# Modulated backbone block: gated convolution, bidirectional recurrence, projection, convolutional feed-forward

A Trainium2 kernel in Tile, and a series of changes to it. Each change is traced through the code, then its result is given.

The kernel normalises 512 token rows, transposes them, modulates them by vectors derived from `c`, and keeps the result as a high and a low part in `Ahi` and `Alo`, so that each product is three matmuls in `mm3`. Weights come in the order of `queue`: a DMA into a `raw` tile, then a scalar-engine copy and a subtraction that fill a `whi`/`wlo` pair, four slots per tag. The recurrent loop over eight blocks puts gate matmuls on PE, tanh and exp on the scalar engine and scans on the vector engine, while the generator `conv31` hands out steps of the 31-tap convolution through `fill`. PSUM is split into two `cv` banks, two two-bank `mm2` tiles and two `mm1` banks. Semaphores follow from the tracked reads and writes of each tile, and a slot passes on when all accesses of its earlier tile are done.

## The inputs

The reference program's inputs, by name, type and shape:

~~~text
x: float32 [1, 512, 1024]
c: float32 [1, 1024]
ctx: float32 [1, 256, 1024]
c_ctx: float32 [1024]
w_ada: float32 [1, 1024, 6144]
b_ada: float32 [1, 6144]
g_pre_mix: float32 [1, 1024]
g_post_mix: float32 [1, 1024]
g_pre_ffn: float32 [1, 1024]
g_post_ffn: float32 [1, 1024]
w_in: float32 [1, 1024, 6144]
dw_conv: float32 [1, 31, 1024]
ln_conv_g: float32 [1, 1024]
ln_conv_b: float32 [1, 1024]
w_proj_conv: float32 [1, 1024, 1024]
lru_conv_w: float32 [1, 4, 1024]
lru_conv_b: float32 [1, 1024]
w_rgate: float32 [1, 2, 16, 64, 64]
b_rgate: float32 [1, 2, 1024]
w_igate: float32 [1, 2, 16, 64, 64]
b_igate: float32 [1, 2, 1024]
lru_lambda: float32 [1, 2, 1024]
w_proj_lru: float32 [1, 1024, 1024]
w_out: float32 [1, 1024, 1024]
w_up: float32 [1, 1024, 5120]
dw_ffn: float32 [1, 3, 3, 5120]
w_down: float32 [1, 2560, 1024]
~~~

## The kernel

This version passes the check below. Parts that the changes do not touch are left out, as marked.

~~~python
from contextlib import ExitStack
import concourse.bass as bass
import concourse.tile as tile
from concourse import mybir
from concourse._compat import with_exitstack
from concourse.masks import make_identity
F32 = mybir.dt.float32
F32R = mybir.dt.float32r
AF = mybir.ActivationFunctionType
ALU = mybir.AluOpType
PSUM = bass.MemoryType.PSUM
D = 1024
NB = 8
T = 512
TC = 256
TA = T + TC
TP = TC + 6
FW = 20
GW = 64
GH = T // GW
EPS = 1e-6
_COLS = [("b_ada", 48), ("g_pre_mix", 8), ("g_post_mix", 8), ("g_pre_ffn", 8), ("g_post_ffn", 8),
         ("ln_g", 8), ("ln_b", 8), ("lru_b", 8), ("b_r", 16), ("b_i", 16), ("lam", 16), ("c", 8), ("c_ctx", 8),
         ("lru_w", 32), ("dw31", 248), ("dw9", 360)]
_OFF = {}
# ... lines 26 to 29 left out
NP = _n
@with_exitstack
def backbone_kernel(es: ExitStack, tc: tile.TileContext, x, ctxt, par, wadq, wada, win, wgate, wpc, wpl, wout,
                    wup, wdn, out):
    nc = tc.nc
    V, S, G, PE = nc.vector, nc.scalar, nc.gpsimd, nc.tensor
    es.enter_context(tc.manual_schedule())
    const = es.enter_context(tc.tile_pool(name="const", bufs=1))
    ring = es.enter_context(tc.tile_pool(name="ring", bufs=1))
    tmp = es.enter_context(tc.tile_pool(name="tmp", bufs=4))
    st = es.enter_context(tc.tile_pool(name="st", bufs=4))
    pa = es.enter_context(tc.tile_pool(name="pa", bufs=1))
    pd = es.enter_context(tc.tile_pool(name="pd", bufs=1))
    es_g = ExitStack()
    pg = es_g.enter_context(tc.tile_pool(name="pg", bufs=1))
    ps_cv = es.enter_context(tc.tile_pool(name="ps_cv", bufs=2, space=PSUM))
    ps_mm = es.enter_context(tc.tile_pool(name="ps_mm", bufs=2, space=PSUM))
    P = const.tile([128, NP], F32, name="P")
    NS = _OFF["lru_w"][0]
    nc.sync.dma_start(out=P[:, 0:NS], in_=par[:, 0:NS])
    def col(name, i=0, n=None):
        o, w = _OFF[name]
        return P[:, o + i:o + (w if n is None else i + n)]
    idn = const.tile([128, 128], F32, name="idn")
    make_identity(nc, idn)
    ones = const.tile([128, 128], F32, name="ones")
    G.memset(ones, 1.0)
    def flat(t):
        return t.rearrange("p a b -> p (a b)") if len(t.shape) == 3 else t
    def mm2(name):
        return ps_mm.tile([128, 1024], F32, tag="mm2", name=name)
    def mm1(name):
        return ps_mm.tile([128, 512], F32, tag="mm1", name=name)
    turn = [0]
    def mm_any(name):
        turn[0] += 1
        return mm1(name) if turn[0] % 2 else mm2(name)[:, 0:512]
    def cv_tile(name):
        return ps_cv.tile([128, 512], F32, tag="cv", name=name)
    def t_tile(name):
        return tmp.tile([128, 512], F32, tag="t", name=name)
    seq, index, raws, ready, pos = [], {}, {}, {}, {"dma": 0, "cvt": 0}
    def queue(key, src, shape, dst=None, raw=False, eng=G):
        index[key] = len(seq)
        seq.append((src, shape, dst, raw, eng))
    def dma_to(i):
        while pos["dma"] < min(len(seq), i + 1):
            n = pos["dma"]
            src, shape = seq[n][:2]
            if n < 5:
                raws[n] = pq.tile([128] + shape, F32, tag="wa", bufs=10, name="raw")
            else:
                raws[n] = ring.tile([128] + shape, F32, tag="raw", bufs=3, name="raw")
            nc.sync.dma_start(out=raws[n], in_=src)
            pos["dma"] += 1
    def cvt_to(i):
        while pos["cvt"] < min(len(seq), i + 1):
            n = pos["cvt"]
            dma_to(n)
            _, shape, dst, raw, eng = seq[n]
            if raw:
                ready[n] = raws.pop(n)
            else:
                if dst is None:
                    hl = (ring.tile([128] + shape, F32R, tag="whi", bufs=4, name="whi"),
                          ring.tile([128] + shape, F32R, tag="wlo", bufs=4, name="wlo"))
                else:
                    hl = dst()
                t = raws.pop(n)
                S.activation(out=flat(hl[0]), in_=flat(t), func=AF.Copy)
                eng.tensor_sub(flat(hl[1]), flat(t), flat(hl[0]))
                ready[n] = hl
            pos["cvt"] += 1
    def W(key, look=2, ahead=2):
        i = index[key]
        cvt_to(i + look)
        dma_to(i + look + ahead)
        return ready[i]
    def mm3(o, lh, ll, rh, rl, first, last):
        PE.matmul(o, lh, rh, start=first, stop=False)
        PE.matmul(o, lh, rl, start=False, stop=False)
        PE.matmul(o, ll, rh, start=False, stop=last)
    def split(src, hi, lo, eng=None):
        S.activation(out=hi, in_=src, func=AF.Copy)
        (eng or V).tensor_sub(lo, src, hi)
    def block(ps, w, rh, rl, ks=range(NB)):
        hi, lo = w
        for k in ks:
            mm3(ps, hi[:, k, :], lo[:, k, :], rh[:, k, :], rl[:, k, :], k == 0, k == NB - 1)
    def rstd_of(ss, name):
        sd = st.tile([128, 1], F32, tag="sd", name="sd" + name)
        S.activation(out=sd, in_=ss, func=AF.Sqrt, scale=1.0 / D, bias=EPS)
        r = st.tile([128, 1], F32, tag="rs", name="rs" + name)
        V.reciprocal(r, sd)
        return r
    es_x = ExitStack()
    plx = es_x.enter_context(tc.tile_pool(name="plx", bufs=1, side="right", reuse_waits="tile"))
    es_r = ExitStack()
    ph = es_r.enter_context(tc.tile_pool(name="ph", bufs=1, side="right", reuse_waits="tile"))
    es_q = ExitStack()
    pq = es_q.enter_context(tc.tile_pool(name="pq", bufs=1, side="right", reuse_waits="tile"))
    xs = pg.tile([128, 4, D], F32, tag="g", name="xs")
    xnT = pd.tile([128, NB, T], F32, tag="d", name="xnT")
    Ahi = pa.tile([128, NB, T], F32R, name="Ahi")
    Alo = pa.tile([128, NB, T], F32R, name="Alo")
    chi = ph.tile([128, NB, TP], F32R, name="chi")
    clo = ph.tile([128, NB, TP], F32R, name="clo")
# ... lines 137 to 139 left out
    w0h = ph.tile([128, NB, 128], F32R, name="w0h")
    w0l = ph.tile([128, NB, 128], F32R, name="w0l")
    def gate_dst():
        return tuple(ph.tile([128, 4, 128], F32R, tag=f"gw{n}", bufs=2, name=f"gw{n}") for n in "hl")
# ... lines 144 to 168 left out
    for b in range(NB):
        if b + 1 < NB:
            queue(("gb", b + 1), win[41 + b], wb)
        queue(("yb", b), wpl[b], wb)
    for b in range(2, NB):
        queue(("ga", b), win[32 + b], wb)
    for b in range(NB):
        queue(("ya", b), wpc[b], wb)
        if 1 < b:
            queue(("wo", b - 2), wout[128 * b - 256:128 * b - 128, :], [D], lambda b=b: wo_dst(b - 2), eng=V)
    for k in (6, 7):
        queue(("wo", k), wout[128 * k:128 * k + 128, :], [D], lambda k=k: wo_dst(k))
    for i in range(FW):
        for s in range(2):
# ... lines 183 to 186 left out
    def norm_a(src_rows, slot, junk):
        if src_rows is not None:
            nc.sync.dma_start(out=slot, in_=src_rows)
        ss = st.tile([128, 1], F32, tag="ss", name="ss")
        S.activation(out=junk, in_=slot if len(junk.shape) == 2 else slot.rearrange("p (a b) -> p a b", b=junk.shape[2]),
                     func=AF.Square, accum_out=ss)
        r = rstd_of(ss, "x")
        V.tensor_scalar(out=slot, in0=slot, scalar1=r, scalar2=None, op0=ALU.mult)
    def norm_b(slot, dst):
        for h in range(2):
            ps = cv_tile("tp_ps")
            for k in range(4):
                PE.transpose(ps[:, 128 * k:128 * k + 128], slot[:, 512 * h + 128 * k:512 * h + 128 * k + 128], idn)
            o, i = dst[:, 4 * h:4 * h + 4, :], ps.rearrange("p (k t) -> p k t", k=4)
            if h:
                S.activation(out=o, in_=i, func=AF.Copy)
            else:
                V.tensor_copy(o, i)
    sT = const.tile([128, NB, 32], F32, name="sT")
    G.memset(sT, 0.0)
    for v, nm in ((0, "c"), (1, "c_ctx")):
        S.activation(out=sT[:, :, v:v + 1], in_=col(nm).unsqueeze(2), func=AF.Silu)
    adl = const.tile([128, 48], F32, name="adl")
    adc = const.tile([128, 16], F32, name="adc")
    ggb = const.tile([128, D], F32, name="ggb")
    gsl = const.tile([128, 8], F32, name="gsl")
    gsc = const.tile([128, 8], F32, name="gsc")
    wq = {}
    def ada_load(q):
        for k2 in range(4):
            wq[q, k2] = pq.tile([128, 2, 512], F32, tag="wa", bufs=10, name="wa")
            nc.sync.dma_start(out=wq[q, k2], in_=wadq[q, :, 2 * k2:2 * k2 + 2, :])
    adp = {}
    def ada_mm(q, k2s=range(4)):
# ... lines 221 to 234 left out
    def ada_h(q):
# ... lines 236 to 239 left out
        for v, dst, gs in ((0, adl, gsl), (1, adc, gsc)):
            V.tensor_add(dst[:, 0:16].rearrange("p (m b) -> p m b", m=2)[:, :, 2 * q:2 * q + 2], tv[:, :, :, v],
                         col("b_ada", 0, 16).rearrange("p (m b) -> p m b", m=2)[:, :, 2 * q:2 * q + 2])
            V.scalar_tensor_tensor(out=gs[:, 2 * q:2 * q + 2], in0=dst[:, 8 + 2 * q:10 + 2 * q], scalar=1.0,
                                   in1=col("g_pre_mix", 2 * q, 2), op0=ALU.add, op1=ALU.mult)
            if v == 0:
                hs = []
                for k in (2 * q, 2 * q + 1):
                    h = t_tile("h")
                    V.tensor_scalar(out=h, in0=xnT[:, k, :], scalar1=gsl[:, k:k + 1], scalar2=adl[:, k:k + 1],
                                    op0=ALU.mult, op1=ALU.add)
                    hs.append(h)
                for k, h in zip((2 * q, 2 * q + 1), hs):
                    split(h, Ahi[:, k, :], Alo[:, k, :])
    def ada_pe(ks, ws, o, first, last):
        for n, (k, w) in enumerate(zip(ks, ws)):
            for j in range(4):
                PE.matmul(o[32 * j:32 * j + 32, :], sT[:, k, :], w[:, 256 * j:256 * j + 256],
                          start=first and n == 0, stop=last and n == len(ws) - 1)
    def ada_cols(m, src, big=None):
        if src is None:
            big = cv_tile("ada_cp") if big is None else big
            src = big[:, 0:256]
            for j in range(4):
                PE.matmul(src[32 * j:32 * j + 32, :], ones[:, 0:32], ggb[:, 256 * j:256 * j + 256], start=True, stop=True)
        R = src
        if big is not None:
            R = t_tile("R2")[:, 0:256]
            V.tensor_copy(R, src)
        def rest(big=big):
            tp = big[:, 256:512]
            for q in range(2):
                PE.transpose(tp[:, 128 * q:128 * q + 128], R[:, 128 * q:128 * q + 128], idn)
            V.tensor_add(adl[:, 8 * m:8 * m + 8].rearrange("p (j q) -> p j q", q=2),
                         tp.rearrange("p (q j v) -> p j q v", q=2, j=4)[:, :, :, 0],
                         col("b_ada", 8 * m, 8).rearrange("p (j q) -> p j q", q=2))
        return rest
    def spread(o, cols, n):
        for i in range(n):
            PE.matmul(o[:, 128 * i:128 * i + 128], cols[:, i:i + 1].broadcast_to([128, 128]), idn, start=True, stop=True)
    def ada_rows(m, gain, dst, big=None):
        cl = adl[:, 8 * m:8 * m + 8]
        V.tensor_mul(cl, cl, col(gain))
        def rest(ns=(0, 1)):
            for n in ns:
                ps = cv_tile("row_ps") if big is None else big
                spread(ps, cl[:, 4 * n:4 * n + 4], 4)
                S.activation(out=dst[:, 512 * n:512 * n + 512], in_=ps, func=AF.Copy)
        return rest
    def warm(ps, n):
        for _ in range(n):
            PE.matmul(ps[:, 0:128], ones, ones, start=True, stop=True)
    psA, psC = mm2("xr_ps"), mm2("vg_ps")
    for t in range(4):
        norm_a(x[128 * t:128 * t + 128, :], xs[:, t, :], flat(Alo[:, 2 * t:2 * t + 2, :]))
    ada_load(0)
    warm(psA, 20)
    for t in range(4):
        norm_b(xs[:, t, :], xnT[:, :, 128 * t:128 * t + 128])
        ada_mm(0, (t,))
    glu = pg.tile([128, NB, T + 30], F32, tag="g", name="glu")
# ... lines 301 to 303 left out
    def gate_act(ps):
        t = t_tile("tg")
        S.activation(out=t, in_=ps, func=AF.Tanh, scale=0.5)
        return t
    def gate_mul(t, ps, dst):
        V.scalar_tensor_tensor(out=dst, in0=t, scalar=1.0, in1=ps, op0=ALU.add, op1=ALU.mult)
    def glu_mul(t, ps, b):
        gate_mul(t, ps, glu[:, b, 15:15 + T])
        n_glu[0] = b + 1
# ... lines 313 to 315 left out
    def firsts(bl, qs):
        for q in qs:
            for n in bl:
                key, ps = first[n]
                block(ps, ready[index[key]], Ahi, Alo, (2 * q, 2 * q + 1))
    def decay_exp():
        lam, e, w = col("lam"), P[:, _OFF["c"][0]:_OFF["c"][0] + 16], nshalf
        S.activation(out=e, in_=lam, func=AF.Abs)
        S.activation(out=e, in_=e, func=AF.Exp, scale=-1.0)
        G.tensor_scalar(out=w, in0=e, scalar1=2.0, scalar2=None, op0=ALU.add)
    def decay_rates():
        lam, e, w, z2 = col("lam"), P[:, _OFF["c"][0]:_OFF["c"][0] + 16], nshalf, shalf
        V.reciprocal(w, w)
        G.tensor_mul(w, w, e)
        G.tensor_mul(z2, w, w)
        terms = [1.0 / (2 * i + 1) for i in range(9)]
        G.tensor_scalar(out=y, in0=z2, scalar1=terms[8], scalar2=terms[7], op0=ALU.mult, op1=ALU.add)
        for i in range(6, -1, -1):
            G.tensor_mul(y, y, z2)
# ... lines 335 to 342 left out
    shalf = const.tile([128, 16], F32, name="shalf")
    nshalf = const.tile([128, 16], F32, name="nshalf")
    y = const.tile([128, 16], F32, name="y")
# ... lines 346 to 352 left out
    xc_tok = [pq.tile([128, D], F32, tag="wa", bufs=10, name="xc_tok") for _ in range(2)]
# ... lines 354 to 374 left out
    pre = st.tile([128, 1], F32, tag="sd", name="pre")
    decay_exp()
    wa = [pq.tile([128, D], F32, tag="wa", bufs=10, name="wa2") for _ in range(NB)]
# ... lines 378 to 381 left out
    def ctx_t(g, t):
        tps[g, t] = cv_tile("tc_ps")
        for k in range(4):
            PE.transpose(tps[g, t][:, 128 * k:128 * k + 128], xc_tok[t][:, 512 * g + 128 * k:512 * g + 128 * k + 128], idn)
    def ctx_h(g, p):
        h = t_tile("h").rearrange("p (a t) -> p a t", a=2)
        for a in range(2):
            for t in range(2):
                k = 4 * g + 2 * p + a
                S.activation(out=h[:, a, 128 * t:128 * t + 128],
                             in_=tps[g, t][:, 256 * p + 128 * a:256 * p + 128 * a + 128], func=AF.Identity,
                             scale=gsc[:, k:k + 1], bias=adc[:, k:k + 1])
        k = 4 * g + 2 * p
        split(h, chi[:, k:k + 2, 3:3 + TC], clo[:, k:k + 2, 3:3 + TC])
    ctx_t(0, 0)
    decay_rates()
# ... lines 398 to 405 left out
    ctx_t(1, 1)
    cvt_to(5)
    ctx_h(1, 0)
    ctx_h(1, 1)
    firsts((0, 3, 4), (3,))
    tb = gate_act(psB[0])
    cvt_to(7)
    tcc = gate_act(psC[:, 512:1024])
    block(psA[:, T:T + TP], ready[0], chi, clo)
    big = cv_tile("ada_cp")
    ada_pe(range(NB), wa, big[:, 0:256], True, True)
    glu_mul(tb, psB[1], 0)
    glu_mul(tcc, psC[:, 0:512], 1)
    ps1 = mm2("xr_ps")
    psg = mm1("g_ps")
    rest = ada_cols(2, big[:, 0:256], big)
    w = W(("g", 2), 2, 2)
    block(psg, w, Ahi, Alo, range(2))
    rest()
    block(psg, w, Ahi, Alo, range(2, NB))
    block(ps1[:, 0:T], W(("xr", 1), 1, 2), Ahi, Alo)
    es_q.close()
    pl = es_r.enter_context(tc.tile_pool(name="pl", bufs=2, side="right", reuse_waits="tile"))
    pge = es_r.enter_context(tc.tile_pool(name="pge", bufs=3, side="right", reuse_waits="tile"))
    lacc = [None]
    def conv31():
        for b0 in range(0, NB, 2):
            while n_glu[0] < b0 + 2 or b0 == 6 and off["k"] < 2 * n_off:
                yield False
            cv = {}
            for b in (b0, b0 + 1):
                cv[b] = cv_tile("cv31")
                if b0 == 6:
                    V.scalar_tensor_tensor(out=cv[b], in0=glu[:, b, 15:15 + T], scalar=col("dw31", 31 * b + 15, 1),
                                           in1=off["acc"][:, 512 * b - 3072:512 * b - 2560], op0=ALU.mult, op1=ALU.add)
                else:
                    V.tensor_scalar(out=cv[b], in0=glu[:, b, 15:15 + T], scalar1=col("dw31", 31 * b + 15, 1),
                                    scalar2=None, op0=ALU.mult)
                yield True
            for k in [i for i in range(1, 31 - n_off * (b0 == 6)) if i != 15] + [0]:
                for b in (b0, b0 + 1):
                    V.scalar_tensor_tensor(out=cv[b] if k else glu[:, b, 0:T], in0=glu[:, b, k:k + T],
                                           scalar=col("dw31", 31 * b + k, 1), in1=cv[b], op0=ALU.mult, op1=ALU.add)
                    yield True
            if b0 == 2:
                lacc[0] = st.tile([128, T], F32, tag="lnacc", bufs=1, name="lnsum")
                G.tensor_add(lacc[0], glu[:, 0, 0:T], glu[:, 1, 0:T])
            elif b0:
                ln_add(b0 - 2)
        ln_add(NB - 2)
    def ln_add(b0):
        for b in (b0, b0 + 1):
            G.tensor_add(lacc[0], lacc[0], glu[:, b, 0:T])
    n_off = 2
    off = {"k": 0}
    def offload(n):
        for _ in range(min(n, 2 * n_off - off["k"])):
            k, b = 30 - off["k"] // 2, 6 + off["k"] % 2
            sc = col("dw31", 31 * b + k, 1)
            a = off["acc"][:, 512 * b - 3072:512 * b - 2560]
            o = a if k == 30 else off["prod"][:, 512 * b - 3072:512 * b - 2560]
            S.activation(out=o, in_=glu[:, b, k:k + T], func=AF.Copy, scale=sc)
            if k != 30:
                G.tensor_add(a, a, o)
            off["k"] += 1
    rec = pd.tile([128, NB, T], F32, tag="d", name="rec")
    filler = conv31()
    def fill(n):
        for _ in range(n):
            if not next(filler, False):
                return
    xcs, lru, was = {}, {}, {}
    def xr_act(b, ps):
        xw = plx.tile([128, 771], F32, tag="xw", name="xw")
        S.activation(out=xw, in_=ps[:, 0:771], func=AF.Identity, scale=col("lru_w", 4 * b + 1, 1),
                     bias=col("lru_b", b, 1))
        return xw
    def xr_post(b, ps, xw, n=1):
        lw = [col("lru_w", 4 * b + k, 1) for k in range(4)]
        V.scalar_tensor_tensor(out=xw[:, 1:771], in0=ps[:, 0:770], scalar=lw[0], in1=xw[:, 1:771], op0=ALU.mult, op1=ALU.add)
        fill(n)
        V.scalar_tensor_tensor(out=xw, in0=ps[:, 1:772], scalar=lw[2], in1=xw, op0=ALU.mult, op1=ALU.add)
        fill(n)
        xc = pl.tile([128, TA], F32, tag="xc", name="xc")
        for o, w in ((0, T), (T, TC)):
            i = o + 3 * (o > 0)
            V.scalar_tensor_tensor(out=xc[:, o:o + w], in0=ps[:, i + 2:i + 2 + w], scalar=lw[3], in1=xw[:, i:i + w],
                                   op0=ALU.mult, op1=ALU.add)
        xcs[b] = xc
    def xc_split(b):
        xh = pl.tile([128, TA], F32R, tag="xh", bufs=1, name="xh")
        xl = pl.tile([128, TA], F32R, tag="xl", bufs=1, name="xl")
        split(xcs[b], xh, xl, G)
        xcs[b] = (xcs[b], xh, xl)
    def gate_mm(b, d, q):
        _, xh, xl = xcs[b]
        gh, gl = ready[index["gate", b]]
        ps = mm2("gate_ps")
        for a0, a1 in ((0, T), (T, TA)):
            mm3(ps[:, a0:a1], gh[:, 2 * d + q, :], gl[:, 2 * d + q, :], xh[:, a0:a1], xl[:, a0:a1], True, True)
        lru[b, d, q] = ps[:, 0:TA]
        return ps
    def gate_tanh(b, d, q):
        i = 16 * q + 8 * d + b
        S.activation(out=lru[b, d, q], in_=lru[b, d, q], func=AF.Tanh, scale=0.5, bias=hb[:, i:i + 1])
    def r_act(b, d):
        gate_tanh(b, d, 0)
        i = 8 * d + b
        tr = lru[b, d, 0]
        a = pl.tile([128, TA], F32, tag="a", bufs=3, name="a")
        S.activation(out=a, in_=tr, func=AF.Exp, scale=nshalf[:, i:i + 1], bias=nshalf[:, i:i + 1])
        S.activation(out=tr, in_=tr, func=AF.Tanh, scale=shalf[:, i:i + 1], bias=shalf[:, i:i + 1])
        e2 = pl.tile([128, TA], F32, tag="e2", name="e2")
        S.activation(out=e2, in_=a, func=AF.Square)
        lru[b, d] = (a, e2)
    def r_dve(b, d):
        e2 = lru[b, d][1]
        V.scalar_tensor_tensor(out=e2, in0=e2, scalar=1.0, in1=lru[b, d, 0], op0=ALU.add, op1=ALU.mult)
    def i_dve(b, d):
        u = pl.tile([128, TA], F32, tag="u", name="u")
        V.scalar_tensor_tensor(out=u, in0=lru[b, d, 1], scalar=1.0, in1=xcs[b][0], op0=ALU.add, op1=ALU.mult)
        lru[b, d, 1] = u
    def scans_act(b):
        for d in range(2):
            e2 = lru[b, d][1]
            S.activation(out=e2, in_=e2, func=AF.Sqrt, scale=0.25)
        if b < NB - 1:
            S.activation(out=pre, in_=ones[:, 0:1], func=AF.Tanh)
    def scans_mul(b):
        for d in range(2):
            (V if b == 7 else (V, G)[d]).tensor_mul(lru[b, d, 1], lru[b, d, 1], lru[b, d][1])
    def scans(b):
        (a0, _), (a1, _) = lru[b, 0], lru[b, 1]
        u0, u1 = lru[b, 0, 1], lru[b, 1, 1]
        hc = pl.tile([128, TC], F32, tag="hc", name="hc")
        V.tensor_tensor_scan(hc, a0[:, T:TA], u0[:, T:TA], 0.0, ALU.mult, ALU.add)
        V.tensor_tensor_scan(rec[:, b, :], a0[:, 0:T], u0[:, 0:T], hc[:, TC - 1:TC], ALU.mult, ALU.add)
        V.tensor_tensor_scan(u1[:, TA - 1::-1], a1[:, TA - 1::-1], u1[:, TA - 1::-1], 0.0, ALU.mult, ALU.add)
        (V if b == 7 else G).tensor_add(rec[:, b, :], rec[:, b, :], u1[:, 0:T])
    gts = {}
    def gt_block(b):
        gts[b] = mm2("gt_ps")[:, 0:512] if b > 6 else mm1("gt_ps")
        block(gts[b], W(("gt", b)), Ahi, Alo)
    def gt_copy(b):
        t = plx.tile([128, 771], F32, tag="xw", name="ge")[:, 0:T] if b == 4 else t_tile("ge")
        S.activation(out=t, in_=gts[b], func=AF.Copy)
        gts[b] = t
    def gt_act(b):
        t = gts[b] if b < 5 else pge.tile([128, T], F32, tag="ge", bufs=3, name="ge")
        S.activation(out=t, in_=gts[b], func=AF.Gelu_apprx_tanh)
        gts[b] = t
    def gt_post(bs):
        for b in bs:
            V.tensor_mul(gts[b], gts[b], rec[:, b, :])
        for b in bs:
            split(gts[b], rgh[:, b, :], rgl[:, b, :], G if b % 3 == 2 else V)
    xr_post(0, psA, xr_act(0, psA), 0)
    xc_split(0)
    tg = gate_act(psg)
    for b in range(1, NB + 1):
        last = b == NB
        if last:
            gt_block(3)
            gt_copy(3)
        else:
# ... lines 571 to 573 left out
            else:
                ps = mm2("xr_ps")
                block(ps[:, 0:T], w, Ahi, Alo)
        if b >= 2:
            scans_act(b - 2)
        if not last:
            block(ps[:, T:T + TP], w, chi, clo)
        fill(8 if last else 4)
        if b >= 2:
            scans_mul(b - 2)
        W(("gate", b - 1))
        gate_mm(b - 1, 0, 0)
        if not last:
            xw = xr_act(b, ps)
        r_act(b - 1, 0)
        if b + 1 < NB:
            psv = mm1("v_ps")
            block(psv, W(("v", b + 1)), Ahi, Alo)
        else:
            gt_block(1 if b < NB else 4)
            gt_copy(1 if b < NB else 4)
        fill(0 if last else 4)
        if not last:
            xr_post(b, ps, xw, 0)
            xc_new = xcs.pop(b)
        r_dve(b - 1, 0)
        if b >= 2:
            scans(b - 2)
        fill(6 if last else 2)
        gate_mm(b - 1, 0, 1)
        if last:
            gt_block(5)
        gate_mm(b - 1, 1, 0)
        gate_tanh(b - 1, 0, 1)
        r_act(b - 1, 1)
        i_dve(b - 1, 0)
        if b + 1 < NB:
            glu_mul(tg, psv, b + 1)
        if b + 2 < NB:
            psg = mm1("g_ps")
            block(psg, W(("g", b + 2)), Ahi, Alo)
        else:
            gt_block((0, 2, 6)[b - 6])
            if not last:
                gt_copy((0, 2)[b - 6])
        fill(3)
        r_dve(b - 1, 1)
        fill(3)
        gate_mm(b - 1, 1, 1)
        gate_tanh(b - 1, 1, 1)
        if not last:
            xcs[b] = xc_new
            xc_split(b)
# ... lines 627 to 630 left out
    gt_block(7)
    scans_mul(7)
    scans(7)
    for b in range(NB):
        gt_act(b)
    es_r.close()
    es_o = ExitStack()
    pw1 = es_o.enter_context(tc.tile_pool(name="pw1", bufs=1, side="right", reuse_waits="tile"))
    es_s = ExitStack()
    prs = es_s.enter_context(tc.tile_pool(name="prs", bufs=1, side="right", reuse_waits="tile"))
    psa = es_s.enter_context(tc.tile_pool(name="psa", bufs=1, side="right", reuse_waits="tile"))
    rgh = prs.tile([128, NB, T], F32R, tag="h", name="rgh")
    rgl = prs.tile([128, NB, T], F32R, tag="l", name="rgl")
    off["acc"] = pw1.tile([128, D], F32, tag="wo2h", name="off_acc")
    off["prod"] = pw1.tile([128, D], F32, tag="wo2l", name="off_prod")
    sa = psa.tile([128, NB, T], F32, name="sa")
    gap = {}
    def ga_mm(b, ks=range(NB), look=2):
        if b not in gap:
            gap[b] = mm_any("ga_ps"), W(("ga", b), look)
        block(*gap[b], Ahi, Alo, ks)
    def ga_act(b):
        S.activation(out=sa[:, b, :], in_=gap[b][0], func=AF.Tanh, scale=0.5)
    turn[0] = 1
    ga_mm(0)
    ga_mm(1, look=1)
    cvt_to(index["gb", 1])
    gt_post(range(NB))
    cvt_to(index["yb", 0])
    yb = pd.tile([128, NB, T], F32, tag="d", name="yb")
    for b in (0, 1):
        ga_act(b)
    offload(4)
    for b in range(-1, NB):
        if b + 1 < NB:
            psg = mm_any("gb_ps")
            block(psg, W(("gb", b + 1)), Ahi, Alo)
            tn = gate_act(psg)
        if b < 0:
            t = tn
            continue
        fill(8 if b else 20)
        offload(2)
        ps = mm_any("yb_ps")
        block(ps, W(("yb", b)), rgh, rgl)
        gate_mul(t, ps, yb[:, b, :])
        t = tn
        fill(7)
        offload(2)
    gs2 = const.tile([128, 8], F32, name="gs2")
    wk = [(2, k) for k in range(NB)] + [(1, k) for k in range(NB)]
    def ada_dma(n):
        was[n] = pw1.tile([128, D], F32, tag=f"wo{n // 2 % 2}{'hl'[n % 2]}", name="wa")
        nc.sync.dma_start(out=was[n], in_=wada[wk[n][0], :, wk[n][1], :])
    def ada4(g):
        ns = range(4 * g, 4 * g + 4)
        ada_pe([wk[n][1] for n in ns], [was[n] for n in ns], acc4[:, 0:256], g % 2 == 0, g % 2 == 1)
        if g < 3:
            for n in ns:
                ada_dma(n + 4)
    for n in range(4):
        ada_dma(n)
    for b in (2, 3):
        ga_mm(b, range(NB if b < 3 else 4))
        fill(7)
    ga_act(2)
    fill(1000)
    mean, acc4 = cv_tile("mean"), cv_tile("ada_cp")
    PE.matmul(mean, ones, lacc[0], start=True, stop=True)
    ga_mm(3, range(4, NB))
    ga_mm(4, look=1)
    ga_mm(5, range(4), look=0)
    sq = prs.tile([128, NB, T], F32, tag="l", name="sq")
    for b in range(NB):
        u = glu[:, b, 0:T]
        V.scalar_tensor_tensor(out=u, in0=mean, scalar=-1.0 / D, in1=u, op0=ALU.mult, op1=ALU.add)
        S.activation(out=sq[:, b, :], in_=u, func=AF.Square)
        if b == 3:
            ga_act(3)
        if b in (3, 5):
            G.tensor_add(sq[:, 1, :], sq[:, 1, :], sq[:, b, :])
        if b > 2 and b % 2:
            V.tensor_add(sq[:, 0, :], sq[:, 0, :], sq[:, b - 1, :])
    V.tensor_add(sq[:, 1, :], sq[:, 1, :], sq[:, 7, :])
    V.tensor_add(sq[:, 0, :], sq[:, 0, :], sq[:, 1, :])
    cvt_to(index["ga", 6])
    ada4(0)
    big = cv_tile("var")
    for t in range(4):
        PE.matmul(big[:, t:t + 1], sq[:, 0, 128 * t:128 * t + 128], ones[:, 0:1], start=True, stop=True)
    ga_mm(5, range(4, 6))
    rv = st.tile([128, 4], F32, tag="rv", bufs=1, name="rv")
    S.activation(out=rv, in_=big[:, 0:4], func=AF.Sqrt, scale=1.0 / D, bias=EPS)
    V.reciprocal(rv, rv)
    spread(big, rv, 4)
    rl = big
    ga_mm(5, range(6, NB))
    ada4(1)
    rest4 = ada_cols(4, acc4[:, 0:256], acc4)
    ga_mm(6, look=1)
    ga_act(4)
    ga_act(5)
    slh = prs.tile([128, NB, T], F32R, tag="h", name="slh")
    sll = prs.tile([128, NB, T], F32R, tag="l", name="sll")
    def ln_lo(b):
        V.tensor_sub(sll[:, b, :], glu[:, b, 0:T], slh[:, b, :])
    for b in range(NB):
        u = glu[:, b, 0:T]
        V.tensor_mul(u, u, rl)
        S.activation(out=u, in_=u, func=AF.Silu, scale=col("ln_g", b, 1), bias=col("ln_b", b, 1))
        S.activation(out=slh[:, b, :], in_=u, func=AF.Copy)
        if b > 1:
            ln_lo(b - 2)
        if b == 3:
            ada4(2)
            ga_mm(7)
        if b == 5:
            cvt_to(index["ya", 0])
    ln_lo(6)
    ln_lo(7)
    ada4(3)
    rest = [rest4, ada_cols(3, acc4[:, 0:256], acc4)]
    for b in (6, 7):
        ga_act(b)
    wog = pg.tile([128, 4, D], F32R, tag="g", name="wog")
    def wo_dst(k):
        if k < 3:
            return (pw1.tile([128, D], F32R, tag=f"wo{k}h", name=f"wo{k}h"),
                    pw1.tile([128, D], F32R, tag=f"wo{k}l", name=f"wo{k}l"))
        if k < 5:
            return wog[:, 2 * k - 6, :], wog[:, 2 * k - 5, :]
        if k < 6:
            return (ring.tile([128, D], F32R, tag="whi", bufs=4, name="whi"),
                    ring.tile([128, D], F32R, tag="wlo", bufs=4, name="wlo"))
        return pw2.tile([128, D], F32R, name=f"wo{k}h"), pw2.tile([128, D], F32R, name=f"wo{k}l")
    def ya_post(b, ps):
        t = t_tile("mm")
        V.scalar_tensor_tensor(out=t, in0=sa[:, b, :], scalar=1.0, in1=ps, op0=ALU.add, op1=ALU.mult)
        V.tensor_add(t, t, yb[:, b, :])
        split(t, Ahi[:, b, :], Alo[:, b, :])
    for b in range(NB):
        ps = mm_any("ya_ps")
        block(ps, W(("ya", b), 0), slh, sll)
        cvt_to(index["ya", min(b + 2, 7)] if b < 7 else index["wo", 5])
        if b < 3:
            rest[b]()
        ya_post(b, ps)
        if b == 1:
            rest += [ada_rows(2, "g_post_mix", ggb)]
            V.scalar_tensor_tensor(out=gs2, in0=adl[:, 32:40], scalar=1.0, in1=col("g_pre_ffn"), op0=ALU.add, op1=ALU.mult)
    es_s.close()
    es_2 = ExitStack()
    pw2 = es_2.enter_context(tc.tile_pool(name="pw2", bufs=1, side="right", reuse_waits="tile"))
    px = es_2.enter_context(tc.tile_pool(name="px", bufs=2, side="right", reuse_waits="tile"))
    cvt_to(index["wo", 7])
    x2 = pd.tile([128, 4, D], F32, tag="d", name="x2")
    nc.sync.dma_start(out=x2, in_=x.rearrange("(t p) d -> p t d", p=128))
    xns = {}
    def proj(t):
        sl = slice(128 * t, 128 * t + 128)
        ps = mm2("y_ps")
        for k in range(NB):
            wh, wl = ready[index["wo", k]]
            for n in range(2):
                ns = slice(512 * n, 512 * n + 512)
                mm3(ps[:, ns], Ahi[:, k, sl], Alo[:, k, sl], wh[:, ns], wl[:, ns], k == 0, k == NB - 1)
        return ps
    def norm2(t, ps):
        jk = px.tile([128, D], F32, tag="jk", bufs=1, name="jk")
        xw = px.tile([128, D], F32, tag="xw", name="xw2")
        ss = st.tile([128, 1], F32, tag="ss", name="ssy")
        S.activation(out=jk, in_=ps, func=AF.Square, scale=0.5, accum_out=ss)
        V.scalar_tensor_tensor(out=xw, in0=ps, scalar=0.5, in1=ggb, op0=ALU.mult, op1=ALU.mult)
        r = rstd_of(ss, "y")
        V.scalar_tensor_tensor(out=x2[:, t, :], in0=xw, scalar=r, in1=x2[:, t, :], op0=ALU.mult, op1=ALU.add)
        ss = st.tile([128, 1], F32, tag="ss", name="ssx2")
        S.activation(out=jk, in_=x2[:, t, :], func=AF.Square, accum_out=ss)
        r = rstd_of(ss, "h")
        V.tensor_scalar(out=xw, in0=x2[:, t, :], scalar1=r, scalar2=None, op0=ALU.mult)
        xns[t] = xw
    def h2(t):
        sl = slice(128 * t, 128 * t + 128)
        for h in range(2):
            hf = px.tile([128, 4, 128], F32, tag="hf", name="hf")
# ... lines 815 to 845 left out
    def up_half(i, s, sl):
        block(ups[i, s][:, sl], ready[index["up", i, s]], Ahi[:, :, sl], Alo[:, :, sl])
# ... lines 848 to 855 left out
    pz = es.enter_context(tc.tile_pool(name="pz", bufs=1, side="right", reuse_waits="tile"))
    zall = pz.tile([128, 4, GH + 2, GW + 2], F32, tag="z", name="zall")
    G.memset(zall[:, :, 0:GH + 2:GH + 1, :], 0.0)
    G.memset(zall[:, :, 1:GH + 1, 0:GW + 2:GW + 1], 0.0)
    zp = [zall[:, i] for i in range(4)]
    def down(i, w, dst, tbs, first, last):
        hi, lo = w
        for t in tbs:
            sl = slice(128 * t, 128 * t + 128)
            mm3(dst[t], ach[:, i, sl], acl[:, i, sl], hi[:, i % 2, :], lo[:, i % 2, :], first, last)
    def down1(i):
        down(i, W(("dn", i // 2)), dn, range(4), i == 0, i == FW - 1)
    zz, cc, fo = {}, {}, {}
    def up_post(i, s, ps):
        z = zp[(2 * i + s) % 4]
        S.activation(out=z[:, 1:1 + GH, 1:1 + GW], in_=ps.rearrange("p (r c) -> p r c", c=GW), func=AF.Copy)
        c = pz.tile([128, GH, GW], F32, tag="cc", bufs=2, name="cc")
        S.activation(out=c, in_=ps.rearrange("p (r c) -> p r c", c=GW), func=AF.Copy,
                     scale=col("dw9", 9 * (i + FW * (1 - s)) + 4, 1))
        zz[i, s], cc[i, s] = z, c
    def act_silu(i):
        S.activation(out=fo[i, 0], in_=fo[i, 0], func=AF.Silu)
    def act_mul(i):
        V.tensor_mul(fo[i, 0], fo[i, 0], fo[i, 1])
        S.activation(out=ach[:, i, :], in_=fo[i, 0], func=AF.Copy)
    def act_lo(i):
        G.tensor_sub(acl[:, i, :], fo[i, 0], ach[:, i, :])
# ... lines 883 to 904 left out
    pact = es.enter_context(tc.tile_pool(name="pact", bufs=1, side="right", reuse_waits="tile"))
    ach = pact.tile([128, FW, T], F32R, name="ach")
    acl = pact.tile([128, FW, T], F32R, name="acl")
    def w2_dst(j):
        if 2 <= j <= 5:
            o = 2 * (j - 2)
            return Ahi[:, o:o + 2, :], Alo[:, o:o + 2, :]
        w2 = pz.tile([128, 4, 512], F32R, tag="z", name="w2")
        return w2[:, 0:2, :], w2[:, 2:4, :]
    for j in range(12):
        queue(("d2", j), wdn[1, j % 10], [2, 512], (lambda j=j: w2_dst(j)) if 2 <= j <= 6 else None)
    def ada5(h):
        n = slice(512 * (h % 2), 512 * (h % 2) + 512)
        sc = sT[:, h // 2, 0:1]
        if h < 2:
            V.tensor_scalar(out=ggb[:, n], in0=was[5], scalar1=sc, scalar2=None, op0=ALU.mult)
        else:
            V.scalar_tensor_tensor(out=ggb[:, n], in0=was[5], scalar=sc, in1=ggb[:, n], op0=ALU.mult, op1=ALU.add)
    def ada5_dma(h):
        n = slice(512 * (h % 2), 512 * (h % 2) + 512)
        was[5] = st.tile([128, 512], F32, tag="lnacc", bufs=1, name="wa")
        nc.sync.dma_start(out=was[5], in_=wada[3, :, h // 2, n])
    def up_full(i, s):
        ps = mm1("up_ps")
        block(ps, W(("up", i, s), 2 if i % 2 == 0 and s == 0 and i > 2 else 3), Ahi, Alo)
        up_post(i, s, ps)
# ... lines 931 to 963 left out
    def d2_step(j, tbs, ends):
        hi, lo = ready[index["d2", j]]
        for i in range(2):
            n = 2 * (j % 10) + i
            for t in tbs:
                sl = slice(128 * t, 128 * t + 128)
                mm3(d2[t], ach[:, n, sl], acl[:, n, sl], hi[:, i, :], lo[:, i, :],
                    j == ends[t][0] and i == 0, j == ends[t][1] and i == 1)
    def final_n(t, n):
        if n == 0:
            fin[t] = st.tile([128, 2], F32, tag="ss2", name="ssf"), []
        jk = pz.tile([128, 512], F32, tag="cc", bufs=2, name="jk")
        ps = (dn[t], d2[t])[n]
        S.activation(out=jk, in_=ps, func=AF.Square, accum_out=fin[t][0][:, n:n + 1])
        if n == 0:
            V.tensor_scalar(out=fin[t][0][:, 0:1], in0=fin[t][0][:, 0:1], scalar1=1.0 / D, scalar2=EPS,
                            op0=ALU.mult, op1=ALU.add)
        o = t_tile("o")
        V.tensor_mul(o, ps, ggb[:, 512 * n:512 * n + 512])
        fin[t][1].append(o)
    def final(t):
        ss, os = fin[t]
        sd = st.tile([128, 1], F32, tag="sd", name="sdf")
        S.activation(out=sd, in_=ss[:, 1:2], func=AF.Sqrt, scale=1.0 / D, bias=ss[:, 0:1])
        r = st.tile([128, 1], F32, tag="rs", name="rsf")
        V.reciprocal(r, sd)
        for n, o in enumerate(os):
            ns = slice(512 * n, 512 * n + 512)
            V.scalar_tensor_tensor(out=o, in0=o, scalar=r, in1=x2[:, t, ns], op0=ALU.mult, op1=ALU.add)
            nc.sync.dma_start(out=out[128 * t:128 * t + 128, ns], in_=o)
# ... lines 994 to 1028 left out
    def vec(a):
        return a.reshape(-1, 128).T
    def taps(a):
        k = a.shape[0]
        return a.reshape(k, -1, 128).transpose(2, 1, 0).reshape(128, -1)
    def blocks(w):
        n = w.shape[1] // 128
        return w.reshape(NB, 128, n, 128).transpose(2, 1, 0, 3)
# ... lines 1037 to 1057 left out
_OUTS = [((T, D), "float32")]
def kernel(**inputs):
# ... lines 1060 to 1066 left out
    for name, a in _layout(inputs).items():
        arrays[f"in_{name}_dram"] = a
        args.append(nc.dram_tensor(f"in_{name}_dram", a.shape, _mybir.dt.from_np(a.dtype), kind="ExternalInput").ap())
    for i, (shape, dtype) in enumerate(_OUTS):
        dt = _mybir.dt.from_np(_np.dtype(dtype))
        args.append(nc.dram_tensor(f"out_{i}_dram", shape, dt, kind="ExternalOutput").ap())
# ... lines 1073 to 1077 left out
~~~

## The check

Each version is built for the chip and then run in the instruction-level simulator with its race detector on. The run must end, and the outputs must be finite and agree with the reference within bounds. A version can fail by a data race (a PSUM bank conflict among them), a semaphore race, a deadlock, NaN or inf, wrong values, a read of memory that it has not written, or a refusal by the build. The simulator fills memory that was never written with NaN and refuses most reads of bytes that still belong to an earlier tile. Tile gives a tile its slot at its first write; tiles of one tag take their slots in the order in which the code first writes them, while other ready work may be reordered; a deadlock over slots is found when the kernel is built.

## Change 1, to the kernel above

~~~diff
--- before.py
+++ after.py
@@ -206,6 +206,8 @@
     G.memset(sT, 0.0)
     for v, nm in ((0, "c"), (1, "c_ctx")):
         S.activation(out=sT[:, :, v:v + 1], in_=col(nm).unsqueeze(2), func=AF.Silu)
+    pre = st.tile([128, 1], F32, tag="sd", name="pre")
+    S.activation(out=pre, in_=ones[:, 0:1], func=AF.Sqrt)
     adl = const.tile([128, 48], F32, name="adl")
     adc = const.tile([128, 16], F32, name="adc")
     ggb = const.tile([128, D], F32, name="ggb")
@@ -246,8 +248,12 @@
                 hs = []
                 for k in (2 * q, 2 * q + 1):
                     h = t_tile("h")
-                    V.tensor_scalar(out=h, in0=xnT[:, k, :], scalar1=gsl[:, k:k + 1], scalar2=adl[:, k:k + 1],
-                                    op0=ALU.mult, op1=ALU.add)
+                    if k:
+                        V.tensor_scalar(out=h, in0=xnT[:, k, :], scalar1=gsl[:, k:k + 1], scalar2=adl[:, k:k + 1],
+                                        op0=ALU.mult, op1=ALU.add)
+                    else:
+                        S.activation(out=h, in_=xnT[:, k, :], func=AF.Identity, scale=gsl[:, k:k + 1],
+                                     bias=adl[:, k:k + 1])
                     hs.append(h)
                 for k, h in zip((2 * q, 2 * q + 1), hs):
                     split(h, Ahi[:, k, :], Alo[:, k, :])
@@ -290,9 +296,21 @@
         for _ in range(n):
             PE.matmul(ps[:, 0:128], ones, ones, start=True, stop=True)
     psA, psC = mm2("xr_ps"), mm2("vg_ps")
+    ss4, sd4 = [st.tile([128, 4], F32, tag="n4" + n, bufs=1, name="n4" + n) for n in "sd"]
     for t in range(4):
-        norm_a(x[128 * t:128 * t + 128, :], xs[:, t, :], flat(Alo[:, 2 * t:2 * t + 2, :]))
+        nc.sync.dma_start(out=xs[:, t, :], in_=x[128 * t:128 * t + 128, :])
     ada_load(0)
+    for t in (1, 0, 3, 2):
+        junk = flat(Alo[:, 2 * t:2 * t + 2, :])
+        if t % 2:
+            V.scalar_tensor_tensor(out=junk, in0=xs[:, t, :], scalar=1.0, in1=xs[:, t, :], op0=ALU.mult, op1=ALU.mult,
+                                   accum_out=ss4[:, t:t + 1])
+            continue
+        S.activation(out=junk, in_=xs[:, t, :], func=AF.Square, accum_out=ss4[:, t:t + 1])
+        for i in (t, t + 1):
+            S.activation(out=sd4[:, i:i + 1], in_=ss4[:, i:i + 1], func=AF.Sqrt, scale=1.0 / D, bias=EPS)
+            V.reciprocal(sd4[:, i:i + 1], sd4[:, i:i + 1])
+            V.tensor_scalar(out=xs[:, i, :], in0=xs[:, i, :], scalar1=sd4[:, i:i + 1], scalar2=None, op0=ALU.mult)
     warm(psA, 20)
     for t in range(4):
         norm_b(xs[:, t, :], xnT[:, :, 128 * t:128 * t + 128])
@@ -537,9 +555,8 @@
     def scans(b):
         (a0, _), (a1, _) = lru[b, 0], lru[b, 1]
         u0, u1 = lru[b, 0, 1], lru[b, 1, 1]
-        hc = pl.tile([128, TC], F32, tag="hc", name="hc")
-        V.tensor_tensor_scan(hc, a0[:, T:TA], u0[:, T:TA], 0.0, ALU.mult, ALU.add)
-        V.tensor_tensor_scan(rec[:, b, :], a0[:, 0:T], u0[:, 0:T], hc[:, TC - 1:TC], ALU.mult, ALU.add)
+        V.tensor_tensor_scan(u0[:, T:TA], a0[:, T:TA], u0[:, T:TA], 0.0, ALU.mult, ALU.add)
+        V.tensor_tensor_scan(rec[:, b, :], a0[:, 0:T], u0[:, 0:T], u0[:, TA - 1:TA], ALU.mult, ALU.add)
         V.tensor_tensor_scan(u1[:, TA - 1::-1], a1[:, TA - 1::-1], u1[:, TA - 1::-1], 0.0, ALU.mult, ALU.add)
         (V if b == 7 else G).tensor_add(rec[:, b, :], rec[:, b, :], u1[:, 0:T])
     gts = {}
@@ -592,7 +609,7 @@
         else:
             gt_block(1 if b < NB else 4)
             gt_copy(1 if b < NB else 4)
-        fill(0 if last else 4)
+        fill(0 if last else 4 if b == 1 else 3)
         if not last:
             xr_post(b, ps, xw, 0)
             xc_new = xcs.pop(b)
@@ -616,9 +633,8 @@
             gt_block((0, 2, 6)[b - 6])
             if not last:
                 gt_copy((0, 2)[b - 6])
-        fill(3)
         r_dve(b - 1, 1)
-        fill(3)
+        fill(6 if b == 1 else 5)
         gate_mm(b - 1, 1, 1)
         gate_tanh(b - 1, 1, 1)
         if not last:
@@ -656,11 +672,8 @@
     ga_mm(1, look=1)
     cvt_to(index["gb", 1])
     gt_post(range(NB))
-    cvt_to(index["yb", 0])
+    cvt_to(index["gb", 2])
     yb = pd.tile([128, NB, T], F32, tag="d", name="yb")
-    for b in (0, 1):
-        ga_act(b)
-    offload(4)
     for b in range(-1, NB):
         if b + 1 < NB:
             psg = mm_any("gb_ps")
@@ -668,6 +681,9 @@
             tn = gate_act(psg)
         if b < 0:
             t = tn
+            ga_act(0)
+            ga_act(1)
+            offload(4)
             continue
         fill(8 if b else 20)
         offload(2)
~~~

The change splits the first norm's sums of squares between the scalar and vector engines, preloads Sqrt, scans the context in place, and shifts fill, ga_act, offload and weight conversions. Two things are to be checked: whether each column of ss4 holds its full sum of squares before the Sqrt reads it, and whether cvt_to(index["gb", 2]) finds free whi and wlo slots without waiting on later matmuls.

The loop takes `t` as 1, 0, 3, 2. For 1 and 3 one vector instruction squares all 1024 elements of `xs[:, t, :]` and accumulates them in `ss4[:, t:t + 1]`, and the loop continues. For 0 and 2 the scalar Square fills its column, and only then does `for i in (t, t + 1)` read columns 0 and 1, later 2 and 3. Each `junk` is a separate pair of `Alo` blocks. Every Sqrt into `sd4` thus follows the one instruction that completes its column, with the tracked dependency as its wait.

The queue runs gb1, yb0, gb2. When `cvt_to(index["gb", 2])` is reached, the only converted weights with matmuls still to be written are gb0 and gb1, since `ga_mm(0)` and `ga_mm(1)` have run all eight k. They hold two of the four `whi` and `wlo` slots; yb0 and gb2 take the other two.

`ga_act(0)` still precedes the next user of its PSUM slot: gb0 takes the other `mm2` slot, and yb0, the next `mm2` tile, comes only after `ga_act(0)`. The context scan leaves its last state in `u0[:, TA - 1:TA]`, outside the `u0[:, 0:T]` that the next scan reads.

Verdict: it passes the check.

Result: the version passed the check.

## Change 2, on top of change 1

~~~diff
--- before.py
+++ after.py
@@ -206,8 +206,6 @@
     G.memset(sT, 0.0)
     for v, nm in ((0, "c"), (1, "c_ctx")):
         S.activation(out=sT[:, :, v:v + 1], in_=col(nm).unsqueeze(2), func=AF.Silu)
-    pre = st.tile([128, 1], F32, tag="sd", name="pre")
-    S.activation(out=pre, in_=ones[:, 0:1], func=AF.Sqrt)
     adl = const.tile([128, 48], F32, name="adl")
     adc = const.tile([128, 16], F32, name="adc")
     ggb = const.tile([128, D], F32, name="ggb")
@@ -609,7 +607,7 @@
         else:
             gt_block(1 if b < NB else 4)
             gt_copy(1 if b < NB else 4)
-        fill(0 if last else 4 if b == 1 else 3)
+        fill(0 if last else 4)
         if not last:
             xr_post(b, ps, xw, 0)
             xc_new = xcs.pop(b)
~~~

The change removes the early pre tile with its Sqrt activation, and makes the fill ahead of xr_post take four steps in every iteration but the last. Two things are to be checked: whether pre is defined and holds a valid sd slot wherever scans_act writes it, and whether conv31, at the new pace, reads each glu block only after glu_mul has written it.

Two lines of the version it starts from bind `pre`; the second, `pre = st.tile([128, 1], F32, tag="sd", name="pre")` just ahead of `decay_exp()`, stays. `scans_act` is first called at b = 2 of the recurrent loop, after that line. Tag `sd` has four slots, and the printed users that come later, `norm2` and `final`, are first written after the last `scans_act` write. `pre` therefore has one slot for its whole life. The deleted Sqrt produced a value that nothing reads; a table load is placed before each activation that needs one (the Trainium skill, "ScalarE: Activation LUTs").

`conv31` starts a pair only once `n_glu[0] < b0 + 2` is false, and `glu_mul` sets `n_glu[0]` after emitting its write; a `False` ends the `fill`. A pair with b0 below 6 takes 62 steps. The loop now offers 16 at b = 1, 15 in each of b = 2 to 7 and 19 at b = 8, 125 in all. The second pair opens at b = 5, when `n_glu[0]` is 6 against 4 needed. Step 125 opens the third at b = 8, with 8 against 6. Every block is written before it is read.

Verdict: it passes the check.

Result: the version passed the check.

## Change 3, on top of change 1

~~~diff
--- before.py
+++ after.py
@@ -659,14 +659,14 @@
     rgl = prs.tile([128, NB, T], F32R, tag="l", name="rgl")
     off["acc"] = pw1.tile([128, D], F32, tag="wo2h", name="off_acc")
     off["prod"] = pw1.tile([128, D], F32, tag="wo2l", name="off_prod")
-    sa = psa.tile([128, NB, T], F32, name="sa")
+    sa2 = [psa.tile([128, NB // 2, T], F32, tag=f"sa{n}", name="sa") for n in range(2)]
     gap = {}
     def ga_mm(b, ks=range(NB), look=2):
         if b not in gap:
             gap[b] = mm_any("ga_ps"), W(("ga", b), look)
         block(*gap[b], Ahi, Alo, ks)
     def ga_act(b):
-        S.activation(out=sa[:, b, :], in_=gap[b][0], func=AF.Tanh, scale=0.5)
+        S.activation(out=sa2[b // 4][:, b % 4, :], in_=gap[b][0], func=AF.Tanh, scale=0.5)
     turn[0] = 1
     ga_mm(0)
     ga_mm(1, look=1)
@@ -674,6 +674,8 @@
     gt_post(range(NB))
     cvt_to(index["gb", 2])
     yb = pd.tile([128, NB, T], F32, tag="d", name="yb")
+    ga_act(1)
+    offload(4)
     for b in range(-1, NB):
         if b + 1 < NB:
             psg = mm_any("gb_ps")
@@ -681,9 +683,6 @@
             tn = gate_act(psg)
         if b < 0:
             t = tn
-            ga_act(0)
-            ga_act(1)
-            offload(4)
             continue
         fill(8 if b else 20)
         offload(2)
@@ -781,7 +780,7 @@
         return pw2.tile([128, D], F32R, name=f"wo{k}h"), pw2.tile([128, D], F32R, name=f"wo{k}l")
     def ya_post(b, ps):
         t = t_tile("mm")
-        V.scalar_tensor_tensor(out=t, in0=sa[:, b, :], scalar=1.0, in1=ps, op0=ALU.add, op1=ALU.mult)
+        V.scalar_tensor_tensor(out=t, in0=sa2[b // 4][:, b % 4, :], scalar=1.0, in1=ps, op0=ALU.add, op1=ALU.mult)
         V.tensor_add(t, t, yb[:, b, :])
         split(t, Ahi[:, b, :], Alo[:, b, :])
     for b in range(NB):
~~~

The change splits sa into two four-block tiles in sa2, and replaces the ga_act and offload(4) calls inside the gb loop with ga_act(1) and offload(4) ahead of it. Two things are to be checked: whether every block of sa2 that ya_post reads has been written by a ga_act call, and whether offload(4) has finished reading glu before conv31 overwrites blocks 6 and 7.

`sa2[0]` holds blocks 0 to 3 and `sa2[1]` blocks 4 to 7, and each block is filled only by `ga_act(b)`. The printed calls are now `ga_act(1)` ahead of the gb loop, `ga_act(2)` and `ga_act(3)` around the layer norm, then 4, 5, 6 and 7. The diff deletes `ga_act(0)` along with the old `ga_act(1)`, and only the latter is put back. `ga_mm(0)` still runs, but its PSUM result is dropped without a reader, and `sa2[0][:, 0, :]` has no write.

`offload(4)` is in order. It emits scalar reads of glu blocks 6 and 7 at k = 30 and 29, which brings `off["k"]` to 4. `conv31` yields `False` at b0 = 6 until then, and overwrites `glu[:, b, 0:T]` only in its last tap, written later, so the tracked read-before-write order holds.

The ya loop reaches `ya_post(0, ps)` first, whose `in0` is `sa2[0][:, 0, :]`. `psa` reuses space of closed right-side pools, so these bytes still belong to earlier tiles of those pools (`pq` held `wa2`, `pge` held `ge`), and the read is refused. A chip would gate block 0 with that stale data.

Verdict: it reads memory that it has not written, or goes out of bounds.

Result: the version read memory that it had not written, or went out of bounds.

~~~text
RuntimeError: Attempt to read data for sbuf tensor sa_2588 (id: 307) accessed memory that's potentially conflicting with
  - wa2_573 (line 395, id: 88)
  - ge_2566 (line 571, id: 300)
~~~
